# A change to a kernel

A Trainium2 kernel in Tile. Each change is traced through the code before it is run; then its result is given, and at the end why.

## The inputs

From the reference program:

~~~python
D_MODEL = 1024
BATCH = 1
SEQ = 512
DEPTH = 2
GRID_W = 64
CTX_LEN = 256
HEAD_DIM = 64
N_HEADS = D_MODEL // HEAD_DIM
HEADS_A = N_HEADS // 2
HEADS_B = N_HEADS - HEADS_A
GQA_GROUP = 4
KV_A = HEADS_A // GQA_GROUP
KV_B = HEADS_B // GQA_GROUP
WINDOW = 128
Q_BLOCK = 128
HEADS_C = D_MODEL // (2 * HEAD_DIM)
FFN_HIDDEN = ((8 * D_MODEL // 3 + 255) // 256) * 256
ROPE_THETA = 10000.0
EPS = 1e-6
NEG_INF = -1e30
N_EVEN = (DEPTH + 1) // 2
N_ODD = DEPTH // 2
EVEN_IN = (HEADS_A + 2 * KV_A + HEADS_B + 2 * KV_B) * HEAD_DIM
EVEN_OUT = (HEADS_A + HEADS_B) * HEAD_DIM
ODD_IN = 3 * 2 * HEADS_C * HEAD_DIM
ODD_OUT = HEADS_C * 2 * HEAD_DIM
kernel_name = "hybrid_dit_window_axial_diff_prefix"
_drawn_inputs = setup_inputs
def setup_inputs(seed: int = 0) -> dict:
    key = jax.random.key(seed)
    ks = jax.random.split(key, 26)
    f32 = jnp.float32
    def nrm(k, shape, s):
        return jax.random.normal(k, shape, f32) * s
    def gain(k, shape):
        return 1.0 + 0.02 * jax.random.normal(k, shape, f32)
    D, F, d = D_MODEL, FFN_HIDDEN, HEAD_DIM
    return {
        "x": nrm(ks[0], (BATCH, SEQ, D), 1.0),
        "c": nrm(ks[1], (BATCH, D), 1.0),
        "ctx": nrm(ks[2], (BATCH, CTX_LEN, D), 1.0),
        "c_ctx": nrm(ks[3], (D,), 1.0),
        "mod_w": nrm(ks[4], (DEPTH, D, 6 * D), 0.5 * D ** -0.5),
        "mod_b": nrm(ks[5], (DEPTH, 6 * D), 0.02),
        "norm_mix_w": gain(ks[6], (DEPTH, D)),
        "norm_ffn_w": gain(ks[7], (DEPTH, D)),
        "ev_w_in": nrm(ks[8], (N_EVEN, D, EVEN_IN), D ** -0.5),
        "ev_w_out": nrm(ks[9], (N_EVEN, EVEN_OUT, D), EVEN_OUT ** -0.5),
        "ev_qn_a": gain(ks[10], (N_EVEN, d)),
        "ev_kn_a": gain(ks[11], (N_EVEN, d)),
        "ev_qn_b": gain(ks[12], (N_EVEN, d)),
        "ev_kn_b": gain(ks[13], (N_EVEN, d)),
        "ev_sink_a": nrm(ks[14], (N_EVEN, HEADS_A), 0.5),
        "od_w_in": nrm(ks[15], (N_ODD, D, ODD_IN), D ** -0.5),
        "od_w_out": nrm(ks[16], (N_ODD, ODD_OUT, D), ODD_OUT ** -0.5),
        "od_qn": gain(ks[17], (N_ODD, d)),
        "od_kn": gain(ks[18], (N_ODD, d)),
        "od_lq1": nrm(ks[19], (N_ODD, d), 0.1),
        "od_lk1": nrm(ks[20], (N_ODD, d), 0.1),
        "od_lq2": nrm(ks[21], (N_ODD, d), 0.1),
        "od_lk2": nrm(ks[22], (N_ODD, d), 0.1),
        "od_subln": gain(ks[23], (N_ODD, 2 * d)),
        "ffn_w_in": nrm(ks[24], (DEPTH, D, 2 * F), D ** -0.5),
        "ffn_w_out": nrm(ks[25], (DEPTH, F, D), F ** -0.5),
    }
def setup_inputs(seed=0):
    import zlib
    import numpy as np
    out = dict(_drawn_inputs(seed))
    spreads = {}
    factors = {'norm_mix_w': 8.0,
     'norm_ffn_w': 6.625,
     'ev_qn_a': 8.0,
     'ev_kn_a': 8.0,
     'ev_qn_b': 8.0,
     'ev_kn_b': 8.0,
     'ev_sink_a': 8.0,
     'od_qn': 8.0,
     'od_kn': 8.0,
     'od_lq1': 8.0,
     'od_lk1': 8.0,
     'od_lq2': 37.516,
     'od_lk2': 8.0,
     'od_subln': 197.35}
    for name, (base, spread) in spreads.items():
        noise = np.random.default_rng([zlib.crc32(name.encode()), seed]).standard_normal(out[name].shape)
        drawn = base * np.exp(spread * noise) if base else spread * noise
        out[name] = __import__('jax').numpy.asarray(drawn.astype(out[name].dtype))
    for name, factor in factors.items():
        out[name] = (out[name] * factor).astype(out[name].dtype)
    return out
~~~

## The kernel

This version passes the check below.

~~~python
import math
from contextlib import ExitStack
import numpy as np
import concourse.bass as bass
import concourse.tile as tile
from concourse import mybir
from concourse._compat import with_exitstack
F32 = mybir.dt.float32
F32R = mybir.dt.float32r
BF16 = mybir.dt.bfloat16
AF = mybir.ActivationFunctionType
ALU = mybir.AluOpType
AX = mybir.AxisListType
AP = bass.AP
P = 128
D = 1024
KT = D // P
SEQ = 512
CTX = 256
NT = (SEQ + CTX) // P
NTX = SEQ // P
TOK = SEQ + CTX
HD = 64
FFN = 2816
NF = FFN // P
EPS = 1e-6
NEG = -1e30
GRID_W = 64
THETA = 10000.0
CTX_FIRST = (4, 5, 0, 1, 2, 3)
WB0, WB1 = 5, 5
MODS = (0, 1, 1, 2)
LAM_INIT = 0.8 - 0.6 * math.exp(-0.3)
C_ID, C_S2, C_MK, C_ONE = 0, 128, 130, 386
C_N = C_ONE + 128
def swap_pairs(ap):
    dims = [list(d) for d in ap.ap]
    step, n = dims[-1]
    return AP(ap.tensor, ap.offset + step, dims[:-1] + [[2 * step, n // 2], [-step, 2]])
def bc(ap, pos, n):
    dims = [list(d) for d in ap.ap]
    return AP(ap.tensor, ap.offset, dims[:pos] + [[0, n]] + dims[pos:])
def dram_rows(ap, n=P):
    return AP(ap.tensor, ap.offset, [[0, n]] + [list(d) for d in ap.ap])
@with_exitstack
def backbone(es: ExitStack, tc: tile.TileContext, x, c, ctx, c_ctx, mod_w, mod_b, norm_mix_w, norm_ffn_w,
             ev_w_in, ev_w_out, ev_qn_a, ev_kn_a, ev_qn_b, ev_kn_b, ev_sink_a,
             od_w_in, od_w_out, od_qn, od_kn, od_lq1, od_lk1, od_lq2, od_lk2, od_subln,
             ffn_w_in, ffn_w_out, consts, rope, out):
    nc = tc.nc
    PSUM = bass.MemoryType.PSUM
    cp = es.enter_context(tc.tile_pool(name="cp", bufs=1))
    keep = es.enter_context(tc.tile_pool(name="keep", bufs=1))
    small = es.enter_context(tc.tile_pool(name="small", bufs=6))
    p_sc = es.enter_context(tc.tile_pool(name="p_sc", bufs=2, space=PSUM))
    p_1 = es.enter_context(tc.tile_pool(name="p_1", bufs=1, space=PSUM))
    turn = {"acc": 0, "tr": 0}
    def phase_pool(name, side="left"):
        return tc.tile_pool(name=name, bufs=1, side=side, reuse_waits="tile")
    class Pool:
        def __init__(self, name, side="left"):
            self.cm = phase_pool(name, side)
            self.pool = self.cm.__enter__()
        def close(self):
            self.cm.__exit__(None, None, None)
    def raw_tile(shape, name):
        return keep.tile(shape, F32, name=name, tag="raw", bufs=2)
    def acc_tile(name, n=512, one=None):
        if one is None:
            one = turn["acc"] = 1 - turn["acc"]
        return p_1.tile([P, 512], F32, name=name, tag=f"acc{one}")[:, :n]
    def tr_tile(name, shape, dt=F32, one=None):
        if one is None:
            one = turn["tr"] = 1 - turn["tr"]
        return p_1.tile(shape, dt, name=name, tag=f"tr{one}")
    def f32(ap):
        return ap.bitcast(F32)
    cst = cp.tile([P, C_N], F32, name="cst")
    nc.sync.dma_start(cst, consts)
    rows = cp.tile([48, P], F32, name="rows")
    nc.scalar.dma_start(rows[0:8, :], c.rearrange("o (k p) -> (o k) p", p=P))
    nc.scalar.dma_start(rows[8:16, :], c_ctx.rearrange("(k p) -> k p", p=P))
    nc.scalar.dma_start(rows[16:32, :], norm_mix_w.rearrange("l (k p) -> (l k) p", p=P))
    nc.scalar.dma_start(rows[32:48, :], norm_ffn_w.rearrange("l (k p) -> (l k) p", p=P))
    brows = cp.tile([96, P], F32, name="brows")
    nc.scalar.dma_start(brows, mod_b.rearrange("l (k p) -> (l k) p", p=P))
    ident = cst[:, C_ID:C_ID + P]
    identr = cp.tile([P, P], F32R, name="identr")
    nc.scalar.copy(identr, ident)
    identb = cp.tile([P, P], BF16, name="identb")
    nc.scalar.copy(identb, ident)
    maskb = cp.tile([P, 2, P], BF16, name="maskb")
    nc.scalar.copy(maskb.rearrange("p a b -> p (a b)"), cst[:, C_MK:C_MK + 2 * P])
    neghalf = cp.tile([P, 8], F32, name="neghalf")
    nc.gpsimd.memset(neghalf, -0.5)
    nc.scalar.activation(rows[0:16, :], rows[0:16, :], AF.Silu)
    pcol = tr_tile("pcol", [P, 48])
    nc.tensor.transpose(pcol, rows, ident[0:48, 0:48])
    cols = cp.tile([P, 48], F32, name="cols")
    nc.vector.tensor_copy(cols, pcol)
    pb = tr_tile("pb", [P, 96])
    nc.tensor.transpose(pb, brows, ident[0:96, 0:96])
    bcol = cp.tile([P, 2, 6, KT], F32, name="bcol")
    nc.vector.tensor_copy(bcol.rearrange("p l j k -> p (l j k)"), pb)
    s_pad = cp.tile([P, KT, 32], F32, name="s_pad")
    nc.gpsimd.memset(s_pad, 0.0)
    nc.vector.tensor_copy(s_pad[:, :, 0:2], cols[:, 0:16].rearrange("p (i k) -> p k i", i=2))
    sel2 = cst[:, C_S2:C_S2 + 2]
    def rsqrt(ss, n, inv, tag):
        r = small.tile([P, n], F32, name="rs_" + tag, tag="rs_" + tag)
        nc.gpsimd.tensor_scalar(r, ss, inv, EPS, ALU.mult, ALU.add)
        nc.gpsimd.tensor_tensor(r, r, neghalf[:, :n], ALU.pow)
        return r
    modc = [cp.tile([P, 6, KT, 2], F32, name=f"modc{l}") for l in range(2)]
    aff = [cp.tile([P, 2, KT, 2], F32, name=f"aff{l}") for l in range(2)]
    def mod_chunk(l, part, n, width, pieces, new_tile, pool, bank, wide=None):
        c0 = part * D + n * width
        ps = p_1.tile([P, width], F32, name="mod", tag=bank) if wide is None else \
            wide.tile([P, 1024], F32, name="mod", tag="sc")[:, :width]
        kp = KT // pieces
        for pc in range(pieces):
            w = new_tile([P, kp, width], "modw")
            nc.sync.dma_start(
                w, mod_w[l, pc * kp * P:(pc + 1) * kp * P, c0:c0 + width].rearrange("(j p) n -> p j n", p=P))
            for a in range(kp):
                k = pc * kp + a
                j = k % 4
                nc.tensor.matmul(ps[32 * j:32 * j + 32, :], s_pad[:, k, :], w[:, a, :],
                                 start=k < 4, stop=k >= 4, tile_position=(0, 32 * j))
        r = pool.tile([P, width], F32, name="modr", tag="modr", bufs=2)
        nc.scalar.copy(r, ps)
        nb = width // P
        k0, k1 = n * nb, (n + 1) * nb
        pc2 = p_1.tile([P, nb, 2], F32, name="modcol", tag=bank)
        for b in range(nb):
            nc.tensor.matmul(pc2[:, b, :], r[:, b * P:(b + 1) * P], sel2, start=True, stop=True)
        nc.vector.tensor_tensor(modc[l][:, part, k0:k1, :], pc2, bc(bcol[:, l, part, k0:k1], 2, 2), ALU.add)
        if part in (1, 4):
            f = 0 if part == 1 else 1
            w0 = 16 + 16 * f + 8 * l
            nc.vector.scalar_tensor_tensor(aff[l][:, f, k0:k1], modc[l][:, part, k0:k1], 1.0,
                                           bc(cols[:, w0 + k0:w0 + k1], 2, 2), ALU.add, ALU.mult)
    def gate_rows(l, part, pool, n):
        res = []
        for i in range(n):
            g = pool.tile([P, D], F32, name=f"g{i}", tag=f"g{i}")
            for h in range(2):
                ps = acc_tile("gps")
                for k in range(4):
                    col = modc[l][:, part, 4 * h + k, i:i + 1]
                    nc.tensor.matmul(ps[:, k * P:(k + 1) * P], col.to_broadcast([P, P]), ident,
                                     start=True, stop=True)
                nc.scalar.copy(g[:, h * 512:(h + 1) * 512], ps)
            res.append(g)
        return res
    hT = [keep.tile([P, KT, TOK], F32R, name="hThi", tag="hThi"),
          keep.tile([P, KT, TOK], F32R, name="hTlo", tag="hTlo")]
    def norm_hT(t, xt, l, f, pool):
        i = 0 if t < NTX else 1
        h = pool.tile([P, D], F32, name="nh", tag="nh", bufs=1)
        ss = small.tile([P, 1], F32, name="nss", tag="nss")
        nc.scalar.activation(h, xt, AF.Square, accum_out=ss)
        r = rsqrt(ss, 1, 1.0 / D, "n")
        nc.scalar.activation(h, xt, AF.Copy, scale=r)
        hc = pool.tile([P, KT, P], F32, name="nhc", tag="nhc", bufs=1)
        for g in range(2):
            pt = tr_tile("npt", [P, 4, P], one=1)
            for k in range(4):
                nc.tensor.transpose(pt[:, k, :], h[:, (4 * g + k) * P:(4 * g + k + 1) * P], ident)
            for k in range(4):
                kk = 4 * g + k
                nc.vector.tensor_scalar(hc[:, kk, :], pt[:, k, :], aff[l][:, f, kk, i:i + 1],
                                        modc[l][:, 3 * f, kk, i:i + 1], ALU.mult, ALU.add)
        hi = hT[0][:, :, t * P:(t + 1) * P]
        nc.scalar.copy(hi, hc)
        nc.vector.tensor_sub(hT[1][:, :, t * P:(t + 1) * P], hc, f32(hi))
    def unit(pool, views, shape, bufs, name, sub=None):
        raw = raw_tile(shape, name + "r")
        for dst, src in views(raw):
            nc.sync.dma_start(dst, src)
        hi = pool.tile(shape, F32R, name=name + "h", tag="whi", bufs=bufs)
        lo = pool.tile(shape, F32R, name=name + "l", tag="wlo", bufs=bufs)
        nc.scalar.copy(hi, raw)
        (sub or nc.vector).tensor_sub(lo, raw, f32(hi))
        return hi, lo
    def load_x(t):
        xt = keep.tile([P, D], F32, name=f"x{t}", tag="xo", bufs=6)
        src = x[0, t * P:(t + 1) * P, :] if t < NTX else ctx[0, (t - NTX) * P:(t - NTX + 1) * P, :]
        nc.sync.dma_start(xt, src)
        return xt
    def rope_raw(pool):
        rp = pool.tile([P, NTX, 2, HD], F32, name="rp", tag="rp")
        nc.sync.dma_start(rp, rope)
        return rp
    def rope_tables(pool, rp, wq, wk):
        w = pool.tile([P, 2, HD], F32, name="rw", tag="rw")
        nc.sync.dma_start(w[:, 0, :], dram_rows(wq))
        nc.sync.dma_start(w[:, 1, :], dram_rows(wk))
        nc.vector.tensor_scalar(w[:, 0, :], w[:, 0, :], HD ** -0.5, None, ALU.mult)
        tb = pool.tile([P, 2, NTX, 2, HD], F32, name="rt", tag="rt")
        for j in range(2):
            nc.vector.tensor_tensor(tb[:, j, :, 0, :], rp[:, :, 0, :], bc(w[:, j, :], 1, NTX), ALU.mult)
            sw = swap_pairs(w[:, j, :])
            nc.vector.tensor_tensor(tb[:, j, :, 1, :].rearrange("p t (a b) -> p t a b", b=2),
                                    rp[:, :, 1, :].rearrange("p t (a b) -> p t a b", b=2),
                                    bc(sw, 1, NTX), ALU.mult)
        return w, tb
    def qk_norm_rope(ps, nq, nk, t, w, tb, pool):
        n = nq + nk
        sq = pool.tile([P, n * HD], F32, name="sq", tag="qz", bufs=2)
        nc.scalar.activation(sq, ps[:, :n * HD], AF.Square)
        ss = small.tile([P, n], F32, name="qss", tag="qss")
        nc.vector.tensor_reduce(ss, sq.rearrange("p (h d) -> p h d", d=HD), AX.X, ALU.add)
        r = rsqrt(ss, n, 1.0 / HD, "q")
        y = pool.tile([P, n, HD], F32, name="qy", tag="qy", bufs=2)
        nc.vector.tensor_tensor(y, ps[:, :n * HD].rearrange("p (h d) -> p h d", d=HD), bc(r, 2, HD), ALU.mult)
        parts = [(0, 0, nq), (1, nq, nk)]
        parts = [p for p in parts if p[2]]
        if t >= NTX:
            for j, h0, m in parts:
                nc.vector.tensor_tensor(y[:, h0:h0 + m], y[:, h0:h0 + m], bc(w[:, j, :], 1, m), ALU.mult)
            return y
        z = pool.tile([P, n, HD], F32, name="qz", tag="qz", bufs=2)
        for j, h0, m in parts:
            sn = tb[:, j, t, 1, :].rearrange("p (a b) -> p a b", b=2)
            ys = y[:, h0:h0 + m].rearrange("p h d -> p (h d)")
            for hh in range(1):
                nc.vector.tensor_tensor(
                    z[:, h0:h0 + m].rearrange("p h (a b) -> p h a b", b=2),
                    swap_pairs(y[:, h0:h0 + m]), bc(sn, 1, m), ALU.mult)
            nc.vector.tensor_tensor(y[:, h0:h0 + m], y[:, h0:h0 + m], bc(tb[:, j, t, 0, :], 1, m), ALU.mult)
        nc.vector.tensor_add(y, y, z)
        return y
    def project(ps, t, ws, c0, c1):
        hs = [hT[j][:, :, t * P:(t + 1) * P] for j in range(2)]
        for k in range(KT):
            whi, wlo = ws[k // 2]
            a, b = whi[:, k % 2, c0:c1], wlo[:, k % 2, c0:c1]
            nc.tensor.matmul(ps, hs[0][:, k, :], a, start=k == 0, stop=False)
            nc.tensor.matmul(ps, hs[0][:, k, :], b, start=False, stop=False)
            nc.tensor.matmul(ps, hs[1][:, k, :], a, start=False, stop=k == KT - 1)
    def residual(xt, ps, g, n, pool):
        tmp = pool.tile([P, 512], F32, name="rtmp", tag="rtmp", bufs=2)
        nc.vector.tensor_mul(tmp, ps, g[:, n * 512:(n + 1) * 512])
        nc.vector.tensor_add(xt[:, n * 512:(n + 1) * 512], xt[:, n * 512:(n + 1) * 512], tmp)
    def split(pool, src, shape, tag, bufs):
        hi = pool.tile(shape, F32R, name=tag + "h", tag=tag + "h", bufs=bufs)
        lo = pool.tile(shape, F32R, name=tag + "l", tag=tag + "l", bufs=bufs)
        nc.scalar.copy(hi, src)
        nc.vector.tensor_sub(lo, src, f32(hi))
        return hi, lo
    def transposed_probs(Pt, heads, tiles, pool):
        res = []
        per = 4 // heads
        for g0 in range(0, len(tiles), per):
            grp = tiles[g0:g0 + per]
            m = len(grp)
            pt = tr_tile("ppt", [P, per, heads, P], one=1)
            for a, kc in enumerate(grp):
                for hh in range(heads):
                    nc.tensor.transpose(pt[:, a, hh, :], Pt[:, hh, kc * P:(kc + 1) * P], ident)
            hi, lo = split(pool, pt[:, :m], [P, m, heads, P], "PT", 2)
            for a in range(m):
                res.append((hi[:, a], lo[:, a]))
        return res
    def in_proj0(b, tabs, wp, st, qp):
        qc, kc, vc = ((b * 256, 512 + 64 * b, 640 + 64 * b) if b < 2 else
                      (768 + (b - 2) * 256, 1280 + 64 * (b - 2), 1408 + 64 * (b - 2)))
        if b % 2 == 0:
            tabs[b // 2] = rope_tables(wp, tabs["rp"], *((ev_qn_a[0], ev_kn_a[0]) if b < 2 else (ev_qn_b[0], ev_kn_b[0])))
        w, tb = tabs[b // 2]
        ws = []
        for u in range(4):
            def views(raw, u=u):
                for c0, c1, s in ((0, 256, qc), (256, 320, kc), (320, 384, vc)):
                    yield raw[:, :, c0:c1], ev_w_in[0, u * 256:(u + 1) * 256, s:s + c1 - c0].rearrange(
                        "(j p) n -> p j n", p=P)
            ws.append(unit(wp, views, [P, 2, 384], WB0, "wi", nc.gpsimd if b else nc.vector))
        kT = st.tile([P, 2, TOK], F32R, name="kT", tag="kT", bufs=2)
        vv = st.tile([P, NT, 2, HD], F32R, name="vv", tag="vv", bufs=2)
        qs = {}
        yield qs, kT, vv
        for t in CTX_FIRST:
            ps = acc_tile("inps", 384, one=0)
            project(ps, t, ws, 0, 384)
            raw = wp.tile([P, 384], F32, name="qkv", tag="qkv", bufs=2)
            nc.scalar.copy(raw, ps)
            nc.scalar.copy(vv[:, t, 0, :], raw[:, 320:384])
            nc.gpsimd.tensor_sub(vv[:, t, 1, :], raw[:, 320:384], f32(vv[:, t, 0, :]))
            y = qk_norm_rope(raw, 4, 1, t, w, tb, wp)
            qd = wp.tile([P, 4, 2, HD], F32R, name="qd", tag="qd")
            nc.scalar.copy(qd[:, :, 0, :], y[:, 0:4])
            nc.vector.tensor_sub(qd[:, :, 1, :], y[:, 0:4], f32(qd[:, :, 0, :]))
            kd = wp.tile([P, 2, 2, HD], F32R, name="kd", tag="kd")
            kb = bc(y[:, 4, :], 1, 2)
            nc.scalar.copy(kd[:, 0], kb)
            nc.gpsimd.tensor_sub(kd[:, 1], kb, f32(kd[:, 0]))
            pt = tr_tile("qpt", [P, 4, P], F32R, one=0)
            for h in range(4):
                nc.tensor.transpose(pt[:, h, :], qd[:, h].rearrange("p a d -> p (a d)"), identr)
            qt = qp.tile([P, 4, P], F32R, name="qt", tag="qt", bufs=4 if qp is wp else 6)
            nc.scalar.copy(qt, f32(pt))
            qs[t] = qt
            pk = tr_tile("kpt", [P, 2, P], F32R, one=0)
            for j in range(2):
                nc.tensor.transpose(pk[:, j, :], kd[:, j].rearrange("p a d -> p (a d)"), identr)
            nc.scalar.copy(kT[:, :, t * P:(t + 1) * P], f32(pk))
            yield
    def attend0(b, t, state, o_t, sink, negsink, mp):
        qs, kT, vv = state
        isA = b < 2
        if t >= NTX:
            xt0, nx = 0, 0
        elif isA:
            xt0 = max(t - 1, 0)
            nx = min(t + 2, NTX) - xt0
        else:
            xt0, nx = 0, NTX
        n = CTX + nx * P
        vt = [4, 5] + list(range(xt0, xt0 + nx))
        for hp in range(2):
            Pt = mp.tile([P, 2, TOK], F32, name="Pt", tag="Pt", bufs=2)
            mx = small.tile([P, 2], F32, name="mx", tag="mx")
            nm = small.tile([P, 2], F32, name="nm", tag="nm")
            sm = small.tile([P, 2], F32, name="sm", tag="sm")
            hs = 4 * b + 2 * hp
            for hh in range(2):
                sc = p_sc.tile([P, 1024], F32, name="sc", tag="sc")
                q = qs[t][:, 2 * hp + hh, :]
                nc.tensor.matmul(sc[:, 256:512], q, kT[:, 0, SEQ:TOK], start=True, stop=False)
                nc.tensor.matmul(sc[:, 256:512], q, kT[:, 1, SEQ:TOK], start=False, stop=True)
                if nx:
                    k0, k1 = xt0 * P, (xt0 + nx) * P
                    masks = []
                    if isA and t > 0:
                        masks.append((t - 1 - xt0, 0))
                    if isA and t < NTX - 1:
                        masks.append((t + 1 - xt0, 1))
                    so = sc[:, 512:512 + nx * P]
                    nc.tensor.matmul(so, q, kT[:, 0, k0:k1], start=True, stop=False)
                    nc.tensor.matmul(so, q, kT[:, 1, k0:k1], start=False, stop=not masks)
                    for a, (kk, mk) in enumerate(masks):
                        nc.tensor.matmul(so[:, kk * P:(kk + 1) * P], identb, maskb[:, mk, :],
                                         start=False, stop=a == len(masks) - 1)
                s = sc[:, 256:256 + n]
                c1 = slice(hh, hh + 1)
                if isA:
                    nc.vector.tensor_reduce(mx[:, c1], s, AX.X, ALU.max)
                    nc.vector.scalar_tensor_tensor(nm[:, c1], mx[:, c1], -1.0, negsink[:, hs + hh:hs + hh + 1],
                                                   ALU.mult, ALU.min)
                else:
                    nc.vector.tensor_reduce(nm[:, c1], s, AX.X, ALU.max, negate=True)
                nc.scalar.activation(Pt[:, hh, :n], s, AF.Exp, bias=nm[:, c1], accum_out=sm[:, c1])
            if isA:
                es_ = small.tile([P, 2], F32, name="es", tag="es")
                nc.gpsimd.tensor_add(es_, nm, sink[:, hs:hs + 2])
                nc.scalar.activation(es_, es_, AF.Exp)
            if isA:
                nc.vector.tensor_add(sm, sm, es_)
            rc = small.tile([P, 2], F32, name="rc", tag="rc")
            nc.vector.reciprocal(rc, sm)
            nc.scalar.activation(Pt[:, 0, :n], Pt[:, 0, :n], AF.Copy, scale=rc[:, 0:1])
            nc.gpsimd.tensor_scalar(Pt[:, 1, :n], Pt[:, 1, :n], rc[:, 1:2], None, ALU.mult)
            PT = transposed_probs(Pt, 2, list(range(n // P)), mp)
            av = acc_tile("av", 256, one=1)
            for a, (hi, lo) in enumerate(PT):
                v = vv[:, vt[a]].rearrange("p a d -> p (a d)")
                nc.tensor.matmul(av, v, hi.rearrange("p h q -> p (h q)"), start=a == 0, stop=False)
                nc.tensor.matmul(av, v, lo.rearrange("p h q -> p (h q)"), start=False, stop=a == len(PT) - 1)
            kt = 2 * b + hp
            tmp = mp.tile([P, P], F32, name="otmp", tag="otmp", bufs=2)
            nc.scalar.copy(tmp[0:64, :], av[64:128, 0:P])
            nc.scalar.copy(tmp[64:128, :], av[0:64, P:2 * P])
            nc.vector.tensor_add(o_t[t][0:64, kt, :], av[0:64, 0:P], tmp[0:64, :])
            nc.vector.tensor_add(o_t[t][64:128, kt, :], av[64:128, P:2 * P], tmp[64:128, :])
    def neg_lambda(mp):
        lqk = mp.tile([HD, 4], F32, name="lqk")
        for j, a in enumerate((od_lq1, od_lk1, od_lq2, od_lk2)):
            nc.sync.dma_start(lqk[:, j:j + 1], a.rearrange("o d -> d o"))
        lpr = mp.tile([HD, 2], F32, name="lpr")
        l3 = lqk.rearrange("p (a b) -> p a b", b=2)
        nc.vector.tensor_tensor(lpr, l3[:, :, 0], l3[:, :, 1], ALU.mult)
        lps = acc_tile("lps", 2, one=1)
        nc.tensor.matmul(lps, cst[0:HD, C_ONE:C_ONE + P], lpr, start=True, stop=True)
        lex = mp.tile([P, 2], F32, name="lex")
        nc.scalar.activation(lex, lps, AF.Exp)
        nlam = mp.tile([P, 1], F32, name="nlam")
        nc.vector.tensor_tensor(nlam, lex[:, 1:2], lex[:, 0:1], ALU.subtract)
        nc.vector.tensor_scalar(nlam, nlam, -LAM_INIT, None, ALU.add)
        return nlam
    def in_proj1(h, tabs, wp, st):
        w, tb = tabs
        ws = []
        for u in range(4):
            def views(raw, u=u):
                for j in range(3):
                    yield raw[:, :, j * P:(j + 1) * P], od_w_in[
                        0, u * 256:(u + 1) * 256, j * D + h * P:j * D + (h + 1) * P].rearrange(
                        "(j p) n -> p j n", p=P)
            ws.append(unit(wp, views, [P, 2, 384], WB1, "wi", nc.gpsimd if h else nc.vector))
        kT = st.tile([P, 2, TOK], F32R, name="kT", tag="kT")
        vv = st.tile([P, NT, 2, P], F32R, name="vv", tag="vv")
        qs = {}
        yield qs, kT, vv
        for t in CTX_FIRST:
            nq = 2 if t < NTX else 0
            n = 384 if nq else 256
            ps = acc_tile("inps", n, one=0)
            project(ps, t, ws, 384 - n, 384)
            raw = wp.tile([P, 384], F32, name="qkv", tag="qkv", bufs=2)
            nc.scalar.copy(raw[:, :n], ps)
            v = raw[:, n - P:n]
            nc.scalar.copy(vv[:, t, 0, :], v)
            nc.gpsimd.tensor_sub(vv[:, t, 1, :], v, f32(vv[:, t, 0, :]))
            y = qk_norm_rope(raw, nq, 2, t, w, tb, wp)
            if nq:
                qd = wp.tile([P, 2, 2, 2, HD], F32R, name="qd", tag="qd")
                yb = bc(y[:, 0:2], 2, 2)
                nc.scalar.copy(qd[:, 0], yb)
                nc.vector.tensor_sub(qd[:, 1], yb, f32(qd[:, 0]))
                pt = tr_tile("qpt", [P, 2, 2, P], F32R, one=0)
                for j in range(2):
                    for a in range(2):
                        nc.tensor.transpose(pt[:, j, a, :], qd[:, j, a].rearrange("p a d -> p (a d)"), identr)
                qt = st.tile([P, 2, 2, P], F32R, name="qt", tag="qt", bufs=4)
                nc.scalar.copy(qt, f32(pt))
                qs[t] = qt
            kd = wp.tile([P, 2, 2, HD], F32R, name="kd", tag="kd")
            nc.scalar.copy(kd[:, :, 0, :], y[:, nq:nq + 2])
            nc.gpsimd.tensor_sub(kd[:, :, 1, :], y[:, nq:nq + 2], f32(kd[:, :, 0, :]))
            pk = tr_tile("kpt", [P, 2, P], F32R, one=0)
            for a in range(2):
                nc.tensor.transpose(pk[:, a, :], kd[:, a].rearrange("p a d -> p (a d)"), identr)
            nc.scalar.copy(kT[:, :, t * P:(t + 1) * P], f32(pk))
            yield
    def attend1(h, t, state, o_t, nlam, subln, mp):
        qs, kT, vv = state
        mx = small.tile([P, 2], F32, name="mx", tag="mx")
        sm = small.tile([P, 2], F32, name="sm", tag="sm")
        E = []
        for a in range(2):
            sc = p_sc.tile([P, 1024], F32, name="sc", tag="sc")
            for s0, k0, k1 in ((256, SEQ, TOK), (512, 0, SEQ)):
                so = sc[:, s0:s0 + k1 - k0]
                nc.tensor.matmul(so, qs[t][:, 0, a, :], kT[:, a, k0:k1], start=True, stop=False)
                nc.tensor.matmul(so, qs[t][:, 1, a, :], kT[:, a, k0:k1], start=False, stop=True)
            s = sc[:, 256:256 + TOK]
            nc.vector.tensor_reduce(mx[:, a:a + 1], s, AX.X, ALU.max, negate=True)
            e = mp.tile([P, 1, TOK], F32, name="e", tag="e", bufs=4)
            nc.scalar.activation(e[:, 0], s, AF.Exp, bias=mx[:, a:a + 1], accum_out=sm[:, a:a + 1])
            E.append(e)
        rc = small.tile([P, 2], F32, name="rc", tag="rc")
        nc.vector.reciprocal(rc, sm)
        rt = small.tile([P, 1], F32, name="rt", tag="rt")
        nc.vector.scalar_tensor_tensor(rt, sm[:, 0:1], nlam, rc[:, 1:2], ALU.mult, ALU.mult)
        nc.vector.scalar_tensor_tensor(E[0][:, 0], E[1][:, 0], rt, E[0][:, 0], ALU.mult, ALU.add)
        PT = transposed_probs(E[0], 1, list(range(NT)), mp)
        av = acc_tile("av", 256, one=1)
        vt = [4, 5, 0, 1, 2, 3]
        for a, (hi, lo) in enumerate(PT):
            v = vv[:, vt[a]].rearrange("p a d -> p (a d)")
            nc.tensor.matmul(av, hi[:, 0], v, start=a == 0, stop=False)
            nc.tensor.matmul(av, lo[:, 0], v, start=False, stop=a == len(PT) - 1)
        o1 = mp.tile([P, P], F32, name="o1", tag="o1", bufs=2)
        nc.scalar.activation(o1, av[:, P:2 * P], AF.Copy, scale=rc[:, 0:1])
        oc = o_t[t][:, h * P:(h + 1) * P]
        nc.vector.scalar_tensor_tensor(oc, av[:, 0:P], rc[:, 0:1], o1, ALU.mult, ALU.add)
        ss = small.tile([P, 1], F32, name="oss", tag="oss")
        nc.scalar.activation(o1, oc, AF.Square, accum_out=ss)
        r = rsqrt(ss, 1, 1.0 / P, "o")
        nc.vector.scalar_tensor_tensor(oc, oc, r, subln, ALU.mult, ALU.mult)
    def out_units(wp, w_out):
        ws = []
        for k in range(KT):
            def views(raw, k=k):
                yield raw, w_out[0, k * P:(k + 1) * P, :]
            ws.append(unit(wp, views, [P, D], 8, "wo"))
        return ws
    def out_proj(l, ws, o_t, xs, ntok, op):
        g = gate_rows(l, 2, op, 2 if ntok > NTX else 1)
        def operand(t):
            if xs[t] is None:
                xs[t] = load_x(t)
            if l == 0:
                return split(op, o_t[t], [P, KT, P], "os", 2)
            ohi = op.tile([P, KT, P], F32R, name="osh", tag="osh", bufs=2)
            olo = op.tile([P, KT, P], F32R, name="osl", tag="osl", bufs=2)
            for q in range(2):
                pt = tr_tile("opt", [P, 4, P], one=0)
                for k in range(4):
                    kk = 4 * q + k
                    nc.tensor.transpose(pt[:, k, :], o_t[t][:, kk * P:(kk + 1) * P], ident)
                nc.scalar.copy(ohi[:, 4 * q:4 * q + 4], pt)
                nc.vector.tensor_sub(olo[:, 4 * q:4 * q + 4], pt, f32(ohi[:, 4 * q:4 * q + 4]))
            return ohi, olo
        nxt = operand(0)
        for t in range(ntok):
            ohi, olo = nxt
            if t + 1 < ntok:
                nxt = operand(t + 1)
            for n in range(2):
                ps = acc_tile("ops")
                for k in range(KT):
                    a, b = (z[:, n * 512:(n + 1) * 512] for z in ws[k])
                    nc.tensor.matmul(ps, ohi[:, k, :], a, start=k == 0, stop=False)
                    nc.tensor.matmul(ps, ohi[:, k, :], b, start=False, stop=False)
                    nc.tensor.matmul(ps, olo[:, k, :], a, start=False, stop=k == KT - 1)
                residual(xs[t], ps, g[0 if t < NTX else 1], n, op)
            norm_hT(t, xs[t], l, 1, op)
    def ffn(l, xs, ntok, wp, fp, done, mods=()):
        n_tok = ntok * P
        segs = [(0, SEQ)] + ([(SEQ, TOK)] if ntok > NTX else [])
        first_segs = segs if ntok > NTX else [(0, SEQ // 2), (SEQ // 2, SEQ)]
        g = None
        for p in range(NF // 2):
            def w_in(c0, name):
                res = []
                for u in range(2):
                    def views(raw, u=u):
                        yield raw, ffn_w_in[l, u * 512:(u + 1) * 512, c0:c0 + 256].rearrange(
                            "(j p) n -> p j n", p=P)
                    res.append(unit(wp, views, [P, 4, 256], 8, name))
                return res
            wg, wu = w_in(p * 256, "wg"), w_in(FFN + p * 256, "wu")
            wo = []
            for j in range(2):
                def views(raw, j=j):
                    yield raw, ffn_w_out[l, (2 * p + j) * P:(2 * p + j + 1) * P, :]
                wo.append(unit(wp, views, [P, D], 8, "wd"))
            hid = []
            for j in range(2):
                def half(w, ps, sgs):
                    for sg in sgs:
                        for k in range(KT):
                            whi, wlo = (z[:, k % 4, j * P:(j + 1) * P] for z in w[k // 4])
                            for a, b, q in ((whi, 0, 0), (whi, 1, 1), (wlo, 0, 2)):
                                for s0, s1 in sg:
                                    nc.tensor.matmul(ps[:, s0:s1], a, hT[b][:, k, s0:s1],
                                                     start=k == 0 and q == 0, stop=k == KT - 1 and q == 2)
                pg, pu = (p_sc.tile([P, 1024], F32, name=name, tag="sc") for name in ("pg", "pu"))
                if p == 0 and j == 0:
                    for s in first_segs:
                        half(wg, pg, [[s]])
                        half(wu, pu, [[s]])
                else:
                    half(wg, pg, [segs])
                    half(wu, pu, [segs])
                pg, pu = pg[:, :n_tok], pu[:, :n_tok]
                sg = fp.tile([P, n_tok], F32, name="sg", tag="sg", bufs=1)
                nc.scalar.activation(sg, pg, AF.Silu)
                nc.vector.tensor_mul(sg, sg, pu)
                hid.append(split(fp, sg, [P, n_tok], "hd", 4))
            if g is None:
                g = gate_rows(l, 5, fp, 2 if ntok > NTX else 1)
            for t in CTX_FIRST[:ntok] if ntok > NTX else range(ntok):
                for n in range(2):
                    ps = acc_tile("dps")
                    for j in range(2):
                        hh, hl = (z[:, t * P:(t + 1) * P] for z in hid[j])
                        a, b = (z[:, n * 512:(n + 1) * 512] for z in wo[j])
                        nc.tensor.matmul(ps, hh, a, start=j == 0, stop=False)
                        nc.tensor.matmul(ps, hh, b, start=False, stop=False)
                        nc.tensor.matmul(ps, hl, a, start=False, stop=j == 1)
                    residual(xs[t], ps, g[0 if t < NTX else 1], n, fp)
                if p == NF // 2 - 1:
                    done(t, fp)
            for i, mod in enumerate(mods[3 * p:3 * p + 3]):
                mod_chunk(*mod, 256, 2, lambda shape, name: fp.tile(shape, F32, name=name, tag="mw"), fp, f"tr{i % 2}")
    start = Pool("start")
    def start_mod(n):
        for part in range(2):
            new = [raw_tile if n == 3 and part == 0 else
                   (lambda shape, name: start.pool.tile(shape, F32, name=name, tag="mw", bufs=6))]
            mod_chunk(0, part, n, 256, 2, new[0], start.pool, f"acc{part}", p_sc)
    xs = {t: load_x(t) for t in CTX_FIRST[:2]}
    start_mod(0)
    start_mod(1)
    xs.update({t: load_x(t) for t in CTX_FIRST[2:]})
    xT = start.pool.tile([P, KT, TOK], F32, name="xT")
    for t in CTX_FIRST:
        h = start.pool.tile([P, D], F32, name="nh", tag="nh")
        ss = small.tile([P, 1], F32, name="nss", tag="nss")
        nc.scalar.activation(h, xs[t], AF.Square, accum_out=ss)
        nc.vector.tensor_scalar(h, xs[t], rsqrt(ss, 1, 1.0 / D, "n"), None, ALU.mult)
        for g in range(2):
            pt = tr_tile("npt", [P, 4, P])
            for k in range(4):
                nc.tensor.transpose(pt[:, k, :], h[:, (4 * g + k) * P:(4 * g + k + 1) * P], ident)
            nc.scalar.copy(xT[:, 4 * g:4 * g + 4, t * P:(t + 1) * P], pt)
    start_mod(2)
    start_mod(3)
    for k in range(KT):
        for i, (s0, s1) in ((1, (SEQ, TOK)), (0, (0, SEQ))):
            nc.vector.tensor_scalar(xT[:, k, s0:s1], xT[:, k, s0:s1], aff[0][:, 0, k, i:i + 1],
                                    modc[0][:, 0, k, i:i + 1], ALU.mult, ALU.add)
        nc.scalar.copy(hT[0][:, k, :], xT[:, k, :])
        nc.vector.tensor_sub(hT[1][:, k, :], xT[:, k, :], f32(hT[0][:, k, :]))
    mods = [(0, part, n) for part in (2, 3, 4, 5) for n in range(4)]
    wp = Pool("mw0", "right")
    tabs = {"rp": rope_raw(wp.pool)}
    def new_mw(shape, name):
        return wp.pool.tile(shape, F32, name=name, tag="mw", bufs=2)
    start.close()
    at = Pool("mix0")
    sink = at.pool.tile([P, 8], F32, name="sink")
    nc.sync.dma_start(sink, dram_rows(ev_sink_a[0]))
    negsink = at.pool.tile([P, 8], F32, name="negsink")
    nc.vector.tensor_scalar(negsink, sink, -1.0, None, ALU.mult)
    proj = in_proj0(0, tabs, wp.pool, at.pool, wp.pool)
    state = next(proj)
    for _ in proj:
        pass
    o_t = [keep.tile([P, KT, P], F32, name=f"o{t}", tag="xo", bufs=6) for t in range(NT)]
    for b in range(4):
        proj = in_proj0(b + 1, tabs, wp.pool, at.pool, (wp if b % 2 else at).pool) if b < 3 else None
        nxt = next(proj) if proj else None
        if b == 3:
            wp.close()
            wp = Pool("w0", "right")
            ws = out_units(wp.pool, ev_w_out)
        for t in CTX_FIRST if proj else range(NT):
            attend0(b, t, state, o_t, sink, negsink, at.pool)
            if proj:
                next(proj)
            for _ in range(MODS[b] if t % 2 or not proj else 0):
                if mods:
                    mod_chunk(*mods.pop(0), 256, 2, new_mw if proj else raw_tile, at.pool, "tr0")
        state = nxt
    at.close()
    op = Pool("op0")
    xs = [None] * NT
    out_proj(0, ws, o_t, xs, NT, op.pool)
    op.close()
    fp = Pool("ffn0")
    ffn(0, xs, NT, wp.pool, fp.pool, lambda t, pool: norm_hT(t, xs[t], 1, 0, pool),
        [(1, part, n) for part in range(6) for n in range(4)])
    wp.close()
    wp = Pool("mw1", "right")
    tabs = rope_tables(wp.pool, rope_raw(wp.pool), od_qn[0], od_kn[0])
    fp.close()
    more = Pool("more")
    at = Pool("mix1")
    subln = at.pool.tile([P, P], F32, name="subln")
    nc.sync.dma_start(subln, dram_rows(od_subln[0]))
    nc.vector.tensor_scalar(subln, subln, 1.0 - LAM_INIT, None, ALU.mult)
    nlam = neg_lambda(at.pool)
    odd = Pool("odd")
    even = Pool("even")
    proj = in_proj1(0, tabs, wp.pool, even.pool)
    state = next(proj)
    for _ in proj:
        pass
    o_t = [keep.tile([P, D], F32, name=f"o{t}", tag="xo", bufs=6) if t < 2 else
           more.pool.tile([P, D], F32, name=f"o{t}", tag="mo", bufs=2) for t in range(NTX)]
    for h in range(8):
        proj = in_proj1(h + 1, tabs, wp.pool, (even if h % 2 else odd).pool) if h < 7 else None
        nxt = next(proj) if proj else None
        if h == 7:
            wp.close()
            even.close()
            wp = Pool("w1", "right")
            ws = out_units(wp.pool, od_w_out)
        for t in range(NTX):
            attend1(h, t, state, o_t, nlam, subln, at.pool)
            if proj:
                for _ in range((2, 2, 1, 1)[t]):
                    next(proj)
        state = nxt
    odd.close()
    at.close()
    op = Pool("op1")
    out_proj(1, ws, o_t, xs, NTX, op.pool)
    op.close()
    more.close()
    fp = Pool("ffn1")
    ffn(1, xs, NTX, wp.pool, fp.pool,
        lambda t, pool: nc.sync.dma_start(out[0, t * P:(t + 1) * P, :], xs[t]))
    fp.close()
    wp.close()
def _constants():
    k = np.zeros((P, C_N), np.float32)
    p = np.arange(P)
    k[:, C_ID:C_ID + P] = np.eye(P)
    k[:, C_S2] = p % 32 == 0
    k[:, C_S2 + 1] = p % 32 == 1
    k[:, C_MK:C_MK + P] = np.where(p[None, :] >= p[:, None], 0.0, NEG)
    k[:, C_MK + P:C_MK + 2 * P] = np.where(p[None, :] <= p[:, None], 0.0, NEG)
    k[:, C_ONE:C_ONE + P] = 1.0
    t = np.arange(SEQ)
    nf = HD // 4
    inv = np.float32(THETA) ** (-np.arange(nf, dtype=np.float32) / np.float32(nf))
    ang = np.concatenate([(t // GRID_W).astype(np.float32)[:, None] * inv,
                          (t % GRID_W).astype(np.float32)[:, None] * inv], axis=-1).astype(np.float32)
    cos, sin = np.cos(ang), np.sin(ang)
    r = np.empty((SEQ, 2, HD), np.float32)
    r[:, 0] = np.repeat(cos, 2, axis=-1)
    r[:, 1, 0::2] = -sin
    r[:, 1, 1::2] = sin
    r = np.ascontiguousarray(r.reshape(NTX, P, 2, HD).transpose(1, 0, 2, 3))
    return {"consts": k, "rope": r}
_INS = ["x", "c", "ctx", "c_ctx", "mod_w", "mod_b", "norm_mix_w", "norm_ffn_w",
        "ev_w_in", "ev_w_out", "ev_qn_a", "ev_kn_a", "ev_qn_b", "ev_kn_b", "ev_sink_a",
        "od_w_in", "od_w_out", "od_qn", "od_kn", "od_lq1", "od_lk1", "od_lq2", "od_lk2", "od_subln",
        "ffn_w_in", "ffn_w_out", "consts", "rope"]
_OUTS = [((1, SEQ, D), "float32")]
def kernel(**inputs):
    import concourse.bacc as _bacc
    import concourse.tile as _tile
    from concourse import mybir as _mybir
    from concourse.bass_utils import run_bass_kernel_spmd as _run
    nc = _bacc.Bacc("TRN2", target_bir_lowering=False, num_devices=1)
    inputs = {**inputs, **_constants()}
    arrays, args = {}, []
    for name in _INS:
        a = np.ascontiguousarray(inputs[name])
        arrays[f"in_{name}_dram"] = a
        args.append(nc.dram_tensor(f"in_{name}_dram", a.shape, _mybir.dt.from_np(a.dtype), kind="ExternalInput").ap())
    for i, (shape, dtype) in enumerate(_OUTS):
        dt = _mybir.dt.from_np(np.dtype(dtype))
        args.append(nc.dram_tensor(f"out_{i}_dram", shape, dt, kind="ExternalOutput").ap())
    with _tile.TileContext(nc, schedule_with_timeline_sim=True) as tc:
        backbone(tc, *args)
    r = _run(nc, [arrays], core_ids=[0])
    got = tuple(r.results[0][f"out_{i}_dram"] for i in range(len(_OUTS)))
    return got[0]
~~~

## The check

Each version is built for the chip and then run in the instruction-level simulator with its race detector on. The run must end, and the outputs must be finite and agree with the reference within bounds. A version can fail by a data race, a semaphore race, a deadlock, NaN or inf, wrong values, a read of memory that it has not written, or a refusal by the build. The simulator fills memory that was never written with NaN and refuses most reads of bytes that still belong to an earlier tile. Tile gives a tile its slot at its first write; tiles of one tag take their slots in the order in which the code first writes them, while other ready work may be reordered; a deadlock over slots is found when the kernel is built.

## Change 1, to the kernel above

~~~diff
--- before.py
+++ after.py
@@ -29,7 +29,7 @@
 THETA = 10000.0
 CTX_FIRST = (4, 5, 0, 1, 2, 3)
 WB0, WB1 = 5, 5
-MODS = (0, 1, 1, 2)
+MODS = (0, 0, 0, 2)
 LAM_INIT = 0.8 - 0.6 * math.exp(-0.3)
 C_ID, C_S2, C_MK, C_ONE = 0, 128, 130, 386
 C_N = C_ONE + 128
@@ -188,11 +188,9 @@
         src = x[0, t * P:(t + 1) * P, :] if t < NTX else ctx[0, (t - NTX) * P:(t - NTX + 1) * P, :]
         nc.sync.dma_start(xt, src)
         return xt
-    def rope_raw(pool):
-        rp = pool.tile([P, NTX, 2, HD], F32, name="rp", tag="rp")
+    def rope_tables(pool, wq, wk):
+        rp = raw_tile([P, NTX, 2, HD], "rp")
         nc.sync.dma_start(rp, rope)
-        return rp
-    def rope_tables(pool, rp, wq, wk):
         w = pool.tile([P, 2, HD], F32, name="rw", tag="rw")
         nc.sync.dma_start(w[:, 0, :], dram_rows(wq))
         nc.sync.dma_start(w[:, 1, :], dram_rows(wk))
@@ -255,7 +253,7 @@
         for g0 in range(0, len(tiles), per):
             grp = tiles[g0:g0 + per]
             m = len(grp)
-            pt = tr_tile("ppt", [P, per, heads, P], one=1)
+            pt = tr_tile("ppt", [P, per, heads, P])
             for a, kc in enumerate(grp):
                 for hh in range(heads):
                     nc.tensor.transpose(pt[:, a, hh, :], Pt[:, hh, kc * P:(kc + 1) * P], ident)
@@ -267,7 +265,7 @@
         qc, kc, vc = ((b * 256, 512 + 64 * b, 640 + 64 * b) if b < 2 else
                       (768 + (b - 2) * 256, 1280 + 64 * (b - 2), 1408 + 64 * (b - 2)))
         if b % 2 == 0:
-            tabs[b // 2] = rope_tables(wp, tabs["rp"], *((ev_qn_a[0], ev_kn_a[0]) if b < 2 else (ev_qn_b[0], ev_kn_b[0])))
+            tabs[b // 2] = rope_tables(wp, *((ev_qn_a[0], ev_kn_a[0]) if b < 2 else (ev_qn_b[0], ev_kn_b[0])))
         w, tb = tabs[b // 2]
         ws = []
         for u in range(4):
@@ -279,6 +277,7 @@
         kT = st.tile([P, 2, TOK], F32R, name="kT", tag="kT", bufs=2)
         vv = st.tile([P, NT, 2, HD], F32R, name="vv", tag="vv", bufs=2)
         qs = {}
+        late = None
         yield qs, kT, vv
         for t in CTX_FIRST:
             ps = acc_tile("inps", 384, one=0)
@@ -288,23 +287,28 @@
             nc.scalar.copy(vv[:, t, 0, :], raw[:, 320:384])
             nc.gpsimd.tensor_sub(vv[:, t, 1, :], raw[:, 320:384], f32(vv[:, t, 0, :]))
             y = qk_norm_rope(raw, 4, 1, t, w, tb, wp)
-            qd = wp.tile([P, 4, 2, HD], F32R, name="qd", tag="qd")
+            qd = wp.tile([P, 4, 2, HD], F32R, name="qd", tag="qd", bufs=2)
             nc.scalar.copy(qd[:, :, 0, :], y[:, 0:4])
             nc.vector.tensor_sub(qd[:, :, 1, :], y[:, 0:4], f32(qd[:, :, 0, :]))
-            kd = wp.tile([P, 2, 2, HD], F32R, name="kd", tag="kd")
+            kd = wp.tile([P, 2, 2, HD], F32R, name="kd", tag="kd", bufs=2)
             kb = bc(y[:, 4, :], 1, 2)
             nc.scalar.copy(kd[:, 0], kb)
             nc.gpsimd.tensor_sub(kd[:, 1], kb, f32(kd[:, 0]))
-            pt = tr_tile("qpt", [P, 4, P], F32R, one=0)
-            for h in range(4):
-                nc.tensor.transpose(pt[:, h, :], qd[:, h].rearrange("p a d -> p (a d)"), identr)
-            qt = qp.tile([P, 4, P], F32R, name="qt", tag="qt", bufs=4 if qp is wp else 6)
-            nc.scalar.copy(qt, f32(pt))
-            qs[t] = qt
-            pk = tr_tile("kpt", [P, 2, P], F32R, one=0)
-            for j in range(2):
-                nc.tensor.transpose(pk[:, j, :], kd[:, j].rearrange("p a d -> p (a d)"), identr)
-            nc.scalar.copy(kT[:, :, t * P:(t + 1) * P], f32(pk))
+            if late:
+                late()
+            def late(t=t, qd=qd, kd=kd):
+                pt = p_1.tile([P, 4, P], F32R, name="qpt", tag="acc0")
+                for h in range(4):
+                    nc.tensor.transpose(pt[:, h, :], qd[:, h].rearrange("p a d -> p (a d)"), identr)
+                qt = qp.tile([P, 4, P], F32R, name="qt", tag="qt", bufs=4 if qp is wp else 6)
+                nc.scalar.copy(qt, f32(pt))
+                qs[t] = qt
+                pk = p_1.tile([P, 2, P], F32R, name="kpt", tag="acc0")
+                for j in range(2):
+                    nc.tensor.transpose(pk[:, j, :], kd[:, j].rearrange("p a d -> p (a d)"), identr)
+                nc.scalar.copy(kT[:, :, t * P:(t + 1) * P], f32(pk))
+            if t == CTX_FIRST[-1]:
+                late()
             yield
     def attend0(b, t, state, o_t, sink, negsink, mp):
         qs, kT, vv = state
@@ -320,7 +324,6 @@
         vt = [4, 5] + list(range(xt0, xt0 + nx))
         for hp in range(2):
             Pt = mp.tile([P, 2, TOK], F32, name="Pt", tag="Pt", bufs=2)
-            mx = small.tile([P, 2], F32, name="mx", tag="mx")
             nm = small.tile([P, 2], F32, name="nm", tag="nm")
             sm = small.tile([P, 2], F32, name="sm", tag="sm")
             hs = 4 * b + 2 * hp
@@ -345,8 +348,9 @@
                 s = sc[:, 256:256 + n]
                 c1 = slice(hh, hh + 1)
                 if isA:
-                    nc.vector.tensor_reduce(mx[:, c1], s, AX.X, ALU.max)
-                    nc.vector.scalar_tensor_tensor(nm[:, c1], mx[:, c1], -1.0, negsink[:, hs + hh:hs + hh + 1],
+                    mx = small.tile([P, 1], F32, name="mx", tag="mx")
+                    nc.vector.tensor_reduce(mx, s, AX.X, ALU.max)
+                    nc.vector.scalar_tensor_tensor(nm[:, c1], mx, -1.0, negsink[:, hs + hh:hs + hh + 1],
                                                    ALU.mult, ALU.min)
                 else:
                     nc.vector.tensor_reduce(nm[:, c1], s, AX.X, ALU.max, negate=True)
@@ -360,7 +364,7 @@
             rc = small.tile([P, 2], F32, name="rc", tag="rc")
             nc.vector.reciprocal(rc, sm)
             nc.scalar.activation(Pt[:, 0, :n], Pt[:, 0, :n], AF.Copy, scale=rc[:, 0:1])
-            nc.gpsimd.tensor_scalar(Pt[:, 1, :n], Pt[:, 1, :n], rc[:, 1:2], None, ALU.mult)
+            nc.vector.tensor_scalar(Pt[:, 1, :n], Pt[:, 1, :n], rc[:, 1:2], None, ALU.mult)
             PT = transposed_probs(Pt, 2, list(range(n // P)), mp)
             av = acc_tile("av", 256, one=1)
             for a, (hi, lo) in enumerate(PT):
@@ -401,6 +405,7 @@
         kT = st.tile([P, 2, TOK], F32R, name="kT", tag="kT")
         vv = st.tile([P, NT, 2, P], F32R, name="vv", tag="vv")
         qs = {}
+        late = None
         yield qs, kT, vv
         for t in CTX_FIRST:
             nq = 2 if t < NTX else 0
@@ -414,24 +419,30 @@
             nc.gpsimd.tensor_sub(vv[:, t, 1, :], v, f32(vv[:, t, 0, :]))
             y = qk_norm_rope(raw, nq, 2, t, w, tb, wp)
             if nq:
-                qd = wp.tile([P, 2, 2, 2, HD], F32R, name="qd", tag="qd")
+                qd = wp.tile([P, 2, 2, 2, HD], F32R, name="qd", tag="qd", bufs=2)
                 yb = bc(y[:, 0:2], 2, 2)
                 nc.scalar.copy(qd[:, 0], yb)
                 nc.vector.tensor_sub(qd[:, 1], yb, f32(qd[:, 0]))
-                pt = tr_tile("qpt", [P, 2, 2, P], F32R, one=0)
-                for j in range(2):
-                    for a in range(2):
-                        nc.tensor.transpose(pt[:, j, a, :], qd[:, j, a].rearrange("p a d -> p (a d)"), identr)
-                qt = st.tile([P, 2, 2, P], F32R, name="qt", tag="qt", bufs=4)
-                nc.scalar.copy(qt, f32(pt))
-                qs[t] = qt
-            kd = wp.tile([P, 2, 2, HD], F32R, name="kd", tag="kd")
+            kd = wp.tile([P, 2, 2, HD], F32R, name="kd", tag="kd", bufs=2)
             nc.scalar.copy(kd[:, :, 0, :], y[:, nq:nq + 2])
             nc.gpsimd.tensor_sub(kd[:, :, 1, :], y[:, nq:nq + 2], f32(kd[:, :, 0, :]))
-            pk = tr_tile("kpt", [P, 2, P], F32R, one=0)
-            for a in range(2):
-                nc.tensor.transpose(pk[:, a, :], kd[:, a].rearrange("p a d -> p (a d)"), identr)
-            nc.scalar.copy(kT[:, :, t * P:(t + 1) * P], f32(pk))
+            if late:
+                late()
+            def late(t=t, nq=nq, qd=qd if nq else None, kd=kd):
+                if nq:
+                    pt = p_1.tile([P, 2, 2, P], F32R, name="qpt", tag="acc0")
+                    for j in range(2):
+                        for a in range(2):
+                            nc.tensor.transpose(pt[:, j, a, :], qd[:, j, a].rearrange("p a d -> p (a d)"), identr)
+                    qt = st.tile([P, 2, 2, P], F32R, name="qt", tag="qt", bufs=4)
+                    nc.scalar.copy(qt, f32(pt))
+                    qs[t] = qt
+                pk = p_1.tile([P, 2, P], F32R, name="kpt", tag="acc0")
+                for a in range(2):
+                    nc.tensor.transpose(pk[:, a, :], kd[:, a].rearrange("p a d -> p (a d)"), identr)
+                nc.scalar.copy(kT[:, :, t * P:(t + 1) * P], f32(pk))
+            if t == CTX_FIRST[-1]:
+                late()
             yield
     def attend1(h, t, state, o_t, nlam, subln, mp):
         qs, kT, vv = state
@@ -550,6 +561,8 @@
                 nc.scalar.activation(sg, pg, AF.Silu)
                 nc.vector.tensor_mul(sg, sg, pu)
                 hid.append(split(fp, sg, [P, n_tok], "hd", 4))
+            for i, mod in enumerate(mods[(3 * p + 1 if p else 0):3 * p + 4]):
+                mod_chunk(*mod, 256, 2, lambda shape, name: fp.tile(shape, F32, name=name, tag="mw"), fp, f"tr{i % 2}")
             if g is None:
                 g = gate_rows(l, 5, fp, 2 if ntok > NTX else 1)
             for t in CTX_FIRST[:ntok] if ntok > NTX else range(ntok):
@@ -564,8 +577,6 @@
                     residual(xs[t], ps, g[0 if t < NTX else 1], n, fp)
                 if p == NF // 2 - 1:
                     done(t, fp)
-            for i, mod in enumerate(mods[3 * p:3 * p + 3]):
-                mod_chunk(*mod, 256, 2, lambda shape, name: fp.tile(shape, F32, name=name, tag="mw"), fp, f"tr{i % 2}")
     start = Pool("start")
     def start_mod(n):
         for part in range(2):
@@ -595,11 +606,9 @@
                                     modc[0][:, 0, k, i:i + 1], ALU.mult, ALU.add)
         nc.scalar.copy(hT[0][:, k, :], xT[:, k, :])
         nc.vector.tensor_sub(hT[1][:, k, :], xT[:, k, :], f32(hT[0][:, k, :]))
-    mods = [(0, part, n) for part in (2, 3, 4, 5) for n in range(4)]
+    mods = [(0, part, n) for part in (2, 3, 4) for n in range(4)]
     wp = Pool("mw0", "right")
-    tabs = {"rp": rope_raw(wp.pool)}
-    def new_mw(shape, name):
-        return wp.pool.tile(shape, F32, name=name, tag="mw", bufs=2)
+    tabs = {}
     start.close()
     at = Pool("mix0")
     sink = at.pool.tile([P, 8], F32, name="sink")
@@ -624,7 +633,7 @@
                 next(proj)
             for _ in range(MODS[b] if t % 2 or not proj else 0):
                 if mods:
-                    mod_chunk(*mods.pop(0), 256, 2, new_mw if proj else raw_tile, at.pool, "tr0")
+                    mod_chunk(*mods.pop(0), 256, 2, raw_tile, at.pool, "acc0")
         state = nxt
     at.close()
     op = Pool("op0")
@@ -633,10 +642,10 @@
     op.close()
     fp = Pool("ffn0")
     ffn(0, xs, NT, wp.pool, fp.pool, lambda t, pool: norm_hT(t, xs[t], 1, 0, pool),
-        [(1, part, n) for part in range(6) for n in range(4)])
+        [(0, 5, n) for n in range(4)] + [(1, part, n) for part in range(6) for n in range(4)])
     wp.close()
     wp = Pool("mw1", "right")
-    tabs = rope_tables(wp.pool, rope_raw(wp.pool), od_qn[0], od_kn[0])
+    tabs = rope_tables(wp.pool, od_qn[0], od_kn[0])
     fp.close()
     more = Pool("more")
     at = Pool("mix1")
~~~

### Trace

1. Hunks in order.
- `MODS` becomes (0, 0, 0, 2).
- `rope_raw` goes; `rope_tables` loads `rp` into tag raw (2 slots).
- `transposed_probs` alternates tr0/tr1.
- `in_proj0` and `in_proj1`: `qd`, `kd` get 2 slots; the transposes move into a deferred `late`, in bank acc0.
- `attend0`: `mx` is [P, 1] per head; the second scaling moves from gpsimd to vector.
- `ffn`: modulation chunks move ahead of `gate_rows`, with slice `3 * p + 1 if p else 0` to `3 * p + 4`.
- Layer 0 part 5 moves from the attention list to the ffn list.
- Attention chunks use `raw_tile` and bank acc0.

2. Are all modulation chunks still made before use? The attention list has parts 2, 3, 4 by 4 pieces = 12. With b = 3, `proj` is None, so `MODS[3]` = 2 for each of 6 tokens: 12 pops, the list ends empty. `out_proj(0, ...)` reads part 2, and `norm_hT` with f = 1 reads part 3 and aff from part 4; all are traced earlier.

The ffn list has 4 + 24 = 28. p = 0 takes 0:4, exactly the four (0, 5, n). p = 1 takes 4:7, p = 4 takes 13:16, p = 8 takes 25:28, p = 9 and 10 nothing. `gate_rows(l, 5, ...)` now follows the p = 0 chunks, so its columns are written. Layer 1 parts 0 and 1 are entries 4 to 11, finished at p = 3, before `done` at p = 10. In ffn 1 `mods` is empty. The counts agree.

3. Python names in `late`. The call `if late: late()` precedes the new `def`, so it runs the previous token's closure; t, qd and kd are bound by defaults. In `in_proj1` the first trips are t = 4, 5 with nq = 0: `qd if nq else None` does not evaluate the unbound `qd`. `qs`, `kT`, `qp`/`st` belong to the same generator. The last trip t = 3 calls late(2) and then late(3) before its `yield`, so `qs` and `kT` are complete after six `next` calls; (2, 2, 1, 1) sums to 6. No consumer reads them early: `state = nxt` is set after the loop.

4. Slots of `qd` and `kd`. Trip t writes qd(t) before late(t-1) reads qd(t-1), so two are live; `bufs=2` covers that. With one slot it would have been a cycle.

5. Does bank acc0 deadlock? First writes in `in_proj0`: inps4, inps5, qpt4, kpt4, inps0, qpt5, kpt5, inps1, qpt0, kpt0, inps2, qpt1, kpt1, inps3, qpt2, kpt2, qpt3, kpt3. Each is released by a scalar copy. inps(t) is released by `nc.scalar.copy(raw, ps)`, independent of late(t-1).

The tight case is b = 0 and b = 2, where `qt` has 4 slots for 6 tokens. qt of tokens 4, 5, 0, 1 fill them; qpt2 sits in acc0 until attend0(b, 4) has read qt4. That attend has nx = 0 and needs only kT and vv of tokens 4 and 5, both written long before, kT from kpt4, kpt5. Its other resources include sc, Pt, PT, tr0/tr1 and acc1 (`one=1`): none is acc0. Then qt5 is freed by attend0(b, 5) for qpt3. Attends on tokens 0 to 3 come later and find kT complete. No chunk takes acc0 in b = 0, 1, 2, since `MODS` is 0 there. So the wait ends.

Next block's weights: `whi` has 5 slots, so unit 1 of b + 1 waits for the last project of b, inps3, which stands before the blocked qpt2. No cycle there either.

6. tr0/tr1 in attention. `ppt` now takes both banks; the projection transposes have left tr0, so only `ppt` uses them here. Does PT with 2 slots block for three groups? Group 3's split waits for group 1's av matmuls, which need only group 1 and acc1; later ready work may go ahead, so it progresses. A group with m = 1 reads only `pt[:, :m]`, the written part.

7. Tag raw. Sequence: start chunk pieces, rp(0), 4 units of b = 0, 4 of b = 1, rp(2), units of b = 2 and so on. rp is 4·2·64·4 = 2048 bytes in a 4096-byte slot. rp(2) is held until the new `tb` (one slot) is written, which waits for the rope reads of b = 1; those depend on b = 1's units, earlier in the order. In b = 3 the out units come first, and their `whi` space waits for mw0's tiles, last read by b = 2's attends and b = 3's projection, none needing a later raw. For layer 1, rp follows the ffn units. This closes.

8. acc0 for chunks at b = 3. `ps` is [P, 256], 1 KiB; `pc2` follows on the same tag after `nc.scalar.copy(r, ps)`. `start=k < 4` opens a group in each of four quadrants, and the Trainium skill says groups in different quadrants of one bank are independent. They share row tile 0, so the row-tile collision does not arise. `pc2` columns each start and stop; a cleared bit harms no finished column, since clearing does not change data. qpt and kpt are 2048 and 1024 bytes in a 2 KiB bank.

9. Operands. `nc.vector.tensor_scalar(Pt[:, 1, :n], ..., rc[:, 1:2])` is SBUF in place with a whole overlap and an SBUF pointer scalar, all from partition 0. `mx` [P, 1] is fully written by the reduce and then read as the input of `scalar_tensor_tensor`; 6 slots, released at once.

10. Space, layer 1 mixing, where mw1 grows by qd 2048 + kd 1024 − rp 2048 = 1024 bytes.
- cp: 7040. keep: 8192 + 49152 + 24576 = 81920. small: 12 tags × 6 × 32 = 2304. Base 91264.
- mw1: 512 + 4096 + 30720 + 3072 + 2048 + 2048 + 4096 + 2048 = 48640.
- more 8192; mix1: 512 + 128 + 12288 + 8192 + 1024 = 22144; odd and even 2 × 20480 = 40960.

Total 211200, against about 208 KiB: it fits by about 1,600. In layer 0, mw0 is 57856 and mix0 about 54336, total about 203456; the mw slots (8192) and rp left. With w0 (65536) the sum is 211136, also inside.

11. ffn chunks ahead of the down projection: banks tr0/tr1 are free, as `norm_hT` of `out_proj` only precedes them and `done` only follows. `mw` with one slot serialises the pieces; nothing earlier waits on them except `gate_rows`, which follows. g and `dps` use acc0/acc1.

12. Weighing. No fault was met. The riskiest access is qpt2 held in acc0 while `qt` has four slots; it closes because `attend0` with `t >= NTX` has `nx = 0` and touches no acc0. The next risk is the layer 1 space, with about 1,600 bytes left. The values are the same arithmetic in a new order. The forecast is a pass.

Verdict before the run: it passes the check (chance of passing: 88 in 100).

### Result

The version passed the check.

## Why change 1 passed

A near version read memory that it had not written, or went out of bounds:

~~~text
RuntimeError: Attempt to read data for sbuf tensor modc0_99 (id: 16) accessed memory that's uninitialized
~~~

From that version to this one:

~~~diff
--- before.py
+++ after.py
@@ -562,4 +562,6 @@
                 nc.vector.tensor_mul(sg, sg, pu)
                 hid.append(split(fp, sg, [P, n_tok], "hd", 4))
+            for i, mod in enumerate(mods[(3 * p + 1 if p else 0):3 * p + 4]):
+                mod_chunk(*mod, 256, 2, lambda shape, name: fp.tile(shape, F32, name=name, tag="mw"), fp, f"tr{i % 2}")
             if g is None:
                 g = gate_rows(l, 5, fp, 2 if ntok > NTX else 1)
@@ -576,6 +578,4 @@
                 if p == NF // 2 - 1:
                     done(t, fp)
-            for i, mod in enumerate(mods[3 * p:3 * p + 3]):
-                mod_chunk(*mod, 256, 2, lambda shape, name: fp.tile(shape, F32, name=name, tag="mw"), fp, f"tr{i % 2}")
     start = Pool("start")
     def start_mod(n):
~~~

The change takes part 5 of layer 0 out of the attention list, `for part in (2, 3, 4)`, and puts its four pieces at the head of the list for `ffn(0, ...)`. Its first consumer is `g = gate_rows(l, 5, fp, 2 if ntok > NTX else 1)` at p = 0, which reads `modc[l][:, part, 4 * h + k, i:i + 1]` for all eight columns.

This version runs `mods[(3 * p + 1 if p else 0):3 * p + 4]` above that call. At p = 0 the slice is 0:4, exactly (0, 5, 0) to (0, 5, 3). Each piece fills two columns, so all eight are written before they are read.

The near version made the pieces after the down projection, with `mods[3 * p:3 * p + 3]`. `gate_rows` then read part 5 with none of it written, and the message names `modc0_99` as uninitialized. Even moved up, three pieces would leave (0, 5, 3), columns 6 and 7, unwritten (not run).

The rule is that the part of a tile that a matmul reads must be written, in code order, before that read; it comes from the code and the message. In the earlier kernel part 5 was finished during attention: 3 + 3 + 12 calls for 16 pieces.

On a chip. No chip run of this version is shown, and a pass in the simulator leaves that open.

The trace in hindsight. Step 2 decided it: it runs the slice at p = 0 as 0:4 and places it before `gate_rows`, the very fault of the near version. One side remark does not hold up: step 4's "With one slot it would have been a cycle." With one slot the write of qd(t) would wait for the transposes of late(t-1), and those need acc0 after inps(t) but nothing of qd(t) or kd(t); by the slot rules stated in the check that is a wait and not a cycle (not run). The verdict does not rest on it. The other steps hold. The slices 4:7, 13:16 and 25:28, the total of 28, the acc0 order, and the sums 211200, 203456 and 211136 all recount. The pass settles two open doubts for the build and the simulator: `qpt` held in acc0 behind four `qt` slots does not deadlock, and the layer 1 pools fit. Step 12 ranked those two as riskiest and did not name the read of `modc[0]` part 5.

To carry over. When a change moves the producer of a lazily computed table into a later loop, run the first trip and check that its slice covers every piece the first consumer reads and stands above that consumer in code order.
